# A change to a kernel

A Trainium2 kernel in raw Bass for eight cores. Each change is traced through the code before it is run; then its result is given, and at the end why.

## The inputs

From the reference program:

~~~python
D_MODEL = 1024
BATCH = 1
SEQ = 1024
DEPTH = 2
N_A_LAYERS = DEPTH // 2
N_B_LAYERS = DEPTH - N_A_LAYERS
PLE_DIM = 256
CONV_WIDTH = 31
CONV_EXPAND = 2
CONV_CH = CONV_EXPAND * D_MODEL
HEAD_DIM = 64
N_HEADS = D_MODEL // HEAD_DIM
ATTN_WIDTH = N_HEADS * HEAD_DIM
DILATION_GROUPS = ((128, 1), (512, 4), (2048, 16))
N_GROUPS = len(DILATION_GROUPS)
ROPE_THETA = 500000.0
ROPE_DIM = HEAD_DIM // 4
EPS = 1e-6
NEG_INF = -1e30
kernel_name = "yoco_conformer_dilated_hybrid"
_drawn_inputs = setup_inputs
def setup_inputs(seed: int = 0) -> dict:
    key = jax.random.key(seed)
    ks = jax.random.split(key, 20)
    f32 = jnp.float32
    def nrm(k, shape, fan_in):
        return jax.random.normal(k, shape, f32) * (fan_in ** -0.5)
    def gain(k, shape):
        return 1.0 + 0.02 * jax.random.normal(k, shape, f32)
    return {
        "x": jax.random.normal(ks[0], (BATCH, SEQ, D_MODEL), f32),
        "p": jax.random.normal(ks[1], (DEPTH, BATCH, SEQ, PLE_DIM), f32),
        "norm_g": gain(ks[2], (DEPTH, D_MODEL)),
        "w_in_a": nrm(ks[3], (N_A_LAYERS, D_MODEL, 3 * CONV_CH), D_MODEL),
        "conv_w": nrm(ks[4], (N_A_LAYERS, CONV_WIDTH, CONV_CH), CONV_WIDTH),
        "conv_b": 0.02 * jax.random.normal(ks[5], (N_A_LAYERS, CONV_CH), f32),
        "ln_g": gain(ks[6], (N_A_LAYERS, CONV_CH)),
        "ln_b": 0.02 * jax.random.normal(ks[7], (N_A_LAYERS, CONV_CH), f32),
        "w_out_a": nrm(ks[8], (N_A_LAYERS, CONV_CH, D_MODEL), CONV_CH),
        "kv_norm_g": gain(ks[9], (D_MODEL,)),
        "w_kv": nrm(ks[10], (D_MODEL, 2 * ATTN_WIDTH), D_MODEL),
        "k_norm_g": gain(ks[11], (HEAD_DIM,)),
        "w_in_b": nrm(ks[12], (N_B_LAYERS, D_MODEL, (N_GROUPS + 1) * ATTN_WIDTH), D_MODEL),
        "q_norm_g": gain(ks[13], (N_B_LAYERS, N_GROUPS, HEAD_DIM)),
        "w_out_b": nrm(ks[14], (N_B_LAYERS, ATTN_WIDTH, D_MODEL), ATTN_WIDTH),
        "ple_norm_g": gain(ks[15], (DEPTH, D_MODEL)),
        "w_ple_gate": nrm(ks[16], (DEPTH, D_MODEL, D_MODEL), D_MODEL),
        "w_ple_proj": nrm(ks[17], (DEPTH, PLE_DIM, D_MODEL), PLE_DIM),
    }
def setup_inputs(seed=0):
    import zlib
    import numpy as np
    out = dict(_drawn_inputs(seed))
    spreads = {}
    factors = {'norm_g': 6.3,
     'conv_b': 4.745,
     'ln_g': 8.0,
     'ln_b': 8.0,
     'kv_norm_g': 8.0,
     'k_norm_g': 8.0,
     'q_norm_g': 8.0,
     'ple_norm_g': 8.0}
    for name, (base, spread) in spreads.items():
        noise = np.random.default_rng([zlib.crc32(name.encode()), seed]).standard_normal(out[name].shape)
        drawn = base * np.exp(spread * noise) if base else spread * noise
        out[name] = __import__('jax').numpy.asarray(drawn.astype(out[name].dtype))
    for name, factor in factors.items():
        out[name] = (out[name] * factor).astype(out[name].dtype)
    return out
~~~

## The kernel

This version passes the check below. Parts that the changes do not touch are left out, as marked.

~~~python
from contextlib import ExitStack
import numpy as np
import concourse.bass as bass
from concourse import mybir
F32 = mybir.dt.float32
F32R = mybir.dt.float32r
BF16 = mybir.dt.bfloat16
ALU = mybir.AluOpType
ACT = mybir.ActivationFunctionType
AX = mybir.AxisListType
CORES = 8
P = 128
BANK = 512
D = 1024
S = 1024
CH = 2 * D
TAPS = 31
HEAD = 64
ROPE = HEAD // 4
PLE = 256
GROUPS = 3
# ... lines 22 to 31 left out
OWN = S // SPLIT
OTHER = NEAR // SPLIT
FAR = OWN - OTHER
NK = OWN + OTHER
# ... lines 36 to 41 left out
TOKENS = [(t, min(P, NK - t)) for t in range(0, NK, P)]
TILES = len(TOKENS)
# ... lines 44 to 67 left out
B_OUTA = 3 * CT
B_PROJ = B_OUTA + 2 * KT
B_GATE = B_PROJ + 2
B_V = B_GATE + KT
B_KQ = B_V + KT
# ... lines 73 to 79 left out
KQ = key_query_blocks()
AT_KQ = {b: B_KQ + n for n, b in enumerate(KQ)}
BLOCKS = B_KQ + len(KQ)
RAWS, PARTS = 3, 4
ACT_HI = list(range(3 * CT + 2 * LEAD)) + [AT_KQ[b] for b in KQ if b[0] == "q" or b[1] >= PARTS - 1]
POOL_HI = [n for n in range(BLOCKS) if n not in ACT_HI]
def with_key(n):
    before = KQ[n - PARTS - B_KQ] if n - PARTS >= B_KQ else ("k", 0)
    return before[1] if before[0] == "k" else before[2] + 3
HI_WITH_KEY = {m: [n for n in ACT_HI if B_KQ <= n <= AT_KQ["q", 1, 3] and with_key(n) == m] for m in range(PAIRS)}
# ... lines 90 to 105 left out
def build(nc, xT, xkT, p0T, p1T, vecs_in, w_in, w1_in, cs_in, qcs_in, qgain_in, ident_in, blk_in, mask_in, out):
    z_dram = nc.dram_tensor("z_dram", (CT * P, NK), F32, kind="Internal").ap()
    with ExitStack() as ctx:
        KB = 1024
        size = 207 * KB + 512
        ctx.enter_context(nc.sbuf_tensor("arena", [P, size], mybir.dt.uint8))
        base = nc.sbuf_base - size
        def at(name, shape, dt, off):
            n = int(np.prod(shape[1:])) * (2 if dt == BF16 else 4)
            assert off % 32 == 0 and off + n <= size, name
            return nc.alloc_sbuf_tensor_at(name, shape, dt, offset=base + off)
        ROW = NK * 4
        H_AT = 0
        U_AT = H_AT + KT * ROW
        Y_AT = U_AT + 64 * KB
        W_AT = Y_AT + CT * ROW
        T_AT = W_AT + (RAWS + 2 * PARTS) * 4 * KB
        H = at("H", [P, KT, NK], F32, H_AT)
        U = at("U", [P, 2 * KT, S], F32R, U_AT)
        UK = at("UK", [P, CT, NK], F32R, U_AT)
        Y = at("Y", [P, CT, NK], F32, Y_AT)
        YR = at("YR", [P, CT, NK], F32R, Y_AT)
# ... lines 128 to 132 left out
        def tail(name, shape, dt):
            off = cursor[0]
            n = int(np.prod(shape[1:])) * (2 if dt == BF16 else 4)
            cursor[0] = off + -(-n // 32) * 32
            return at(name, shape, dt, off)
# ... lines 138 to 145 left out
        r_at = cursor[0]
        R = tail("R", [P, NK], F32)
        SIG = tail("SIG", [P, S], F32)
        u1_at = cursor[0]
        TMP = tail("TMP", [P, NK], F32)
        glu_at = cursor[0]
        GLU = tail("GLU", [P, NK], F32)
        masks = tail("masks", [P, MASKS], BF16)
        cos = tail("cos", [P, NK], F32)
        sin = tail("sin", [P, NK], F32)
        qcs = tail("qcs", [P, 2 * ROPE], F32)
        qgain = tail("qgain", [P, GROUPS * P], F32)
        u1_lo_at = cursor[0]
        p0 = tail("p0", [P, PK, NK], F32)
        p1 = tail("p1", [P, PK, P], F32)
        r6 = tail("r6", [P, 3, 2 * GROUPS], F32)
        small = tail("small", [P, 16], F32)
        r_tok = tail("r_tok", [P, TILES], F32)
        linv = tail("linv", [P, 2], F32)
        hroot = tail("hroot", [P, 2], F32)
        u1 = at("u1", [P, KT, P], F32, u1_at)
        u1_lo = at("u1_lo", [P, KT, P], F32R, u1_lo_at)
        sg = at("sg", [P, 3, P], F32, u1_lo_at + KT * P * 4)
        assert KT * P <= 2 * NK and (KT + 3) * P <= PK * NK
# ... lines 170 to 173 left out
        assert (KT + 3) * S <= CT * NK
        glu = at("glu", [P, 2, SPLIT, PAD + OWN], F32, H_AT)
        prod = at("prod", [P, 2, NK], F32, H_AT + 2 * SPLIT * (PAD + OWN) * 4)
        part = at("part", [P, 2, NK], F32, H_AT + 2 * SPLIT * (PAD + OWN) * 4 + 2 * ROW)
        sum_sq = at("sum_sq", [P, NK], F32, H_AT + 2 * SPLIT * (PAD + OWN) * 4 + 4 * ROW)
        assert 2 * SPLIT * (PAD + OWN) * 4 + 5 * ROW <= KT * ROW
# ... lines 180 to 182 left out
        U_FREE = U_AT + CT * ROW
        p_hi = at("p_hi", [P, PK, NK], F32R, U_FREE)
        p_lo = at("p_lo", [P, PK, NK], F32R, U_FREE + PK * ROW)
        pp = at("pp", [P, KT, NK], F32, Y_AT)
        V_hi = at("V_hi", [P, KT, NK], F32R, Y_AT)
        V_lo = at("V_lo", [P, KT, NK], F32R, Y_AT + KT * ROW)
        gsq = at("gsq", [P, NK], F32, U_FREE)
        keys = at("keys", [P, PAIRS, NK], F32, U_AT)
        v_many = at("v_many", [P, TILES - 1, D], F32, U_FREE)
        v_last = at("v_last", [P, 1, D], F32, U_AT + KT * ROW)
        u1_hi = at("u1_hi", [P, KT, P], F32R, U_AT + KT * ROW + 4 * KB)
        K_AT = U_AT + KT * ROW + 8 * KB
        raw_g, k_square, r_k, shuf, turned_k = (
            at(n, [P, NK], F32, K_AT + j * ROW)
            for j, n in enumerate(("raw_g", "k_square", "r_k", "shuf", "turned_k")))
        assert K_AT + 5 * ROW <= U_FREE
# ... lines 199 to 208 stand in the diff
        probT = at("probT", [P, 2, TILES * P], F32, off); off += 2 * TILES * P * 4
        qT = at("qT", [P, 2, GROUPS, P], F32, off); off += 2 * GROUPS * P * 4
        otok = at("otok", [P, 2, P], F32, off); off += 2 * P * 4
        oT = at("oT", [P, PAIRS, P], F32, off); off += PAIRS * P * 4
        assert off <= W_AT
        h2 = at("h2", [P, D], F32, H_AT)
        h2_square = at("h2_square", [P, D], F32, H_AT + 4 * KB)
        hT = at("hT", [P, KT, P], F32, H_AT + 8 * KB)
        gate1 = at("gate1", [P, D], F32, H_AT + 12 * KB)
        res = at("res", [P, D], F32, H_AT + 16 * KB)
        psum = ctx.enter_context(nc.psum_tensor("psum", [P, 8 * BANK], F32))
        def bank(b, n=1):
            return psum[:, b * BANK:(b + n) * BANK]
        def halves(ap):
            return ap.rearrange("p (h n) -> p h n", h=2)
        def wide(b):
            return bank(b, 2)[:, 0:NK]
        GB, GA, GZ = bank(0, 2), bank(2, 2), bank(4, 2)
        Z_BANKS = (4, 0)
        RAW_B, RAW_A = bank(4, 2), bank(6, 2)
        CONV = (psum[:, 6 * BANK:6 * BANK + OWN], psum[:, 7 * BANK:7 * BANK + OTHER])
        ACC = [0, 6, 4]
        STAT = wide(2)
        E2 = wide(6)
        K_ACC = [ACC[0]] + [ACC[1 + m % 2] for m in range(1, PAIRS)]
        V_BANKS = [ACC[j] + h for j in range(3) for h in range(2)]
        QP = (bank(0), bank(6))
        SC = (psum[:, BANK:BANK + NEAR], psum[:, 2 * BANK:2 * BANK + G1W], psum[:, 3 * BANK:3 * BANK + G2W])
        PT = psum[:, 4 * BANK:4 * BANK + TILES * P]
        PVO = [bank(7)[:, k * HEAD:(k + 1) * HEAD] for k in range(2)]
        OT = bank(7)[:, 2 * HEAD:2 * HEAD + P]
        OUT = (bank(6), bank(0))
        EMB = bank(1, 2)
        H2_T = bank(4, 2)
        GATE1 = (bank(3), bank(7))
        def sem(name):
            return ctx.enter_context(nc.semaphore(name))
        w_in_s = [sem(f"w_in{s}") for s in range(RAWS)]
        w1_in_s = [sem(f"w1_in{s}") for s in range(SLOTS1)]
        w_hi_pool, w_hi_act, w_split, gemm_done, w1_used = (
            sem(s) for s in ("w_hi_pool", "w_hi_act", "w_split", "gemm_done", "w1_used"))
        x_in = [sem(f"x_in{k}") for k in range(KT)]
        gain_in, vecs_s, misc_in, consts, zero_set = sem("gain_in"), sem("vecs_s"), sem("misc_in"), sem("consts"), sem("zero_set")
        x_sq, x_sum, x_stat = sem("x_sq"), sem("x_sum"), sem("x_stat")
        raw_hi, raw_lo, raw_used, raw_b, raw_a, frame_used = (
            sem(s) for s in ("raw_hi", "raw_lo", "raw_used", "raw_b", "raw_a", "frame_used"))
        n_log, n_root, n_tmp, n_hi, n_lo = (sem(s) for s in ("n_log", "n_root", "n_tmp", "n_hi", "n_lo"))
        sig_ready, glu_ready, glu_pad, conv_step, y_ready = (
            sem(s) for s in ("sig_ready", "glu_ready", "glu_pad", "conv_step", "y_ready"))
        z_ready, z_stored = sem("z_ready"), sem("z_stored")
        sums_zero, part_first, prod_ready, part_add, sq_ready, sum_add, sq_add = (
            sem(s) for s in ("sums_zero", "part_first", "prod_ready", "part_add", "sq_ready", "sum_add", "sq_add"))
        ln_stat, mean_copied, ln_step, ln_log, ln_root, x_back, rope_in = (
            sem(s) for s in ("ln_stat", "mean_copied", "ln_step", "ln_log", "ln_root", "x_back", "rope_in"))
        z_back = [sem("z_back0"), sem("z_back1")]
        y_cent, y_norm, y_silu, yz_ready, yz_hi, yz_lo = (
            sem(s) for s in ("y_cent", "y_norm", "y_silu", "yz_ready", "yz_hi", "yz_lo"))
        h_mix, h_sq, h_sum, h_stat = sem("h_mix"), sem("h_sq"), sem("h_sum"), sem("h_stat")
        p_high, p_low, proj_part, pp_ready = sem("p_high"), sem("p_low"), sem("proj_part"), sem("pp_ready")
        gate_sig, gate_mul, h_gate, g_sq, g_sum, g_stat = (
            sem(s) for s in ("gate_sig", "gate_mul", "h_gate", "g_sq", "g_sum", "g_stat"))
        v_high, v_low, eps_row_set, r_turned, r_copied, k_eps = (
            sem(s) for s in ("v_high", "v_low", "eps_row_set", "r_turned", "r_copied", "k_eps"))
        v_acc, v_ready, u1_ready, u1_high, u1_low = (
            sem(s) for s in ("v_acc", "v_ready", "u1_ready", "u1_high", "u1_low"))
        k_gain, k_sq, k_stat, k_log, k_root, k_step, k_ready = (
            sem(s) for s in ("k_gain", "k_sq", "k_stat", "k_log", "k_root", "k_step", "k_ready"))
# ... lines 276 to 283 stand in the diff
            sem(s) for s in ("pt_ready", "pt_copied", "o_ready", "o_tok", "ot_ready", "ot_copied"))
        h2_ready, h2_turned, hT_ready, h2_sq, h2_log, h2_root, g1_sig, g1_mul, res_ready, out_done = (
            sem(s) for s in ("h2_ready", "h2_turned", "hT_ready", "h2_sq", "h2_log", "h2_root",
                             "g1_sig", "g1_mul", "res_ready", "out_done"))
        MISC = 7 * 16
        sq_buf = (GLU, SIG[:, 0:NK])
        gsq_buf = (GLU, gsq)
        scratch = (TMP[:, :], SIG[:, 0:NK])
        mean = SIG[:, 0:NK]
        eps_row = SIG[:, 0:NK]
        gained = (raw_g, TMP)
        def vec(col):
            return vecs[:, col:col + 1]
        def tap(par, j):
            back = TAPS - 1 - j
            near, far = PAD - back // 2, PAD - (back + 1) // 2
# ... lines 300 to 303 left out
        def pieces(ap):
            return ap[:, 0:OWN], ap[:, OWN:NK]
        def v_tile(t):
            return v_many[:, t, :] if t < TILES - 1 else v_last[:, 0, :]
        LOWEST = [[small[:, 4 * b + g:4 * b + g + 1] for g in range(GROUPS)] for b in range(2)]
# ... lines 309 to 312 left out
        def _(sp):
            for n in range(BLOCKS):
# ... lines 315 to 327 left out
                if n == PARTS:
# ... lines 329 to 331 left out
                    sp.dma_start(qcs[:, :], qcs_in).then_inc(misc_in, 16)
                    sp.dma_start(qgain[:, :], qgain_in).then_inc(misc_in, 16)
                    sp.dma_start(p0[:, :, :], p0T).then_inc(misc_in, 16)
                    sp.dma_start(p1[:, :, :], p1T).then_inc(misc_in, 16)
            for n in range(len(ORDER1)):
# ... lines 337 to 339 left out
                elif n < SLOTS1:
                    sp.wait_ge(gemm_done, BLOCKS)
# ... lines 342 to 345 left out
        def _(pool):
# ... lines 347 to 349 left out
            def split(n):
                pool.wait_ge(w_in_s[n % RAWS], (n // RAWS + 1) * 16)
                if n >= PARTS:
                    pool.wait_ge(gemm_done, n - PARTS + 1)
                pool.tensor_tensor(zero[:, 1:2], zero[:, 0:1], zero[:, 0:1], ALU.add)
# ... lines 355 to 365 left out
            def add_products(c, lo, hi):
                for k in range(lo, hi):
# ... lines 368 to 373 left out
                    pool.tensor_tensor(part[:, c % 2, :], part[:, c % 2, :], prod[:, g % 2, :],
                                       ALU.add).then_inc(part_add, 1)
            def add_channel(c):
# ... lines 377 to 379 left out
                pool.tensor_tensor(sum_y[:, :], sum_y[:, :], Y[:, c, :], ALU.add).then_inc(sum_add, 1)
# ... lines 381 to 383 left out
                pool.tensor_tensor(sum_sq[:, :], sum_sq[:, :], R[:, :], ALU.add).then_inc(sq_add, 1)
# ... lines 385 to 416 left out
            for k in range(PK):
                low(B_OUTA + PARTS + k)
                pool.tensor_tensor(zero[:, 1:2], zero[:, 0:1], zero[:, 0:1], ALU.add)
# ... lines 420 to 431 left out
        def _(pe):
            U_hi, U_lo = U[:, 0:KT, :], U[:, KT:2 * KT, :]
            UK_hi, UK_lo = UK[:, 0:KT, :], UK[:, KT:2 * KT, :]
            def whole(ap):
                return [(ap[:, h * BANK:(h + 1) * BANK], h * BANK, BANK) for h in range(2)]
            def slots(ap):
                return [(ap[:, 0:OWN], 0, OWN), (ap[:, S - OTHER:S], OWN, OTHER)]
            def dense(ap):
                return [(ap[:, 0:OWN], 0, OWN), (ap[:, OWN:NK], OWN, OTHER)]
            def product(acc, n, wk, x_hi, x_lo, cut, start, stop):
                cols = slice(wk * P, wk * P + P)
                parts = ((W_hi, x_hi), (W_hi, x_lo), (W_lo, x_hi))
                for j, (w, x) in enumerate(parts):
                    for xs, to, n_cols in cut(x):
                        last = pe.matmul(acc[:, to:to + n_cols], w[:, n % PARTS, cols], xs,
                                         start=start and j == 0, stop=stop and j == 2)
                return last
            def gemm(n, acc, hi, lo, cut, start=True, stop=True, ready=None, shift=0, each=None):
                pe.wait_ge(w_split, n + 1)
                for k in range(KT):
                    if ready is not None:
                        pe.wait_ge(ready[0], ready[1] + k + 1)
                    last = product(acc, n, k, hi[:, k + shift, :], lo[:, k + shift, :], cut,
# ... lines 455 to 458 left out
            def add_stat(lhsT, squares, acc, start, stop, signal):
                n = squares.shape[-1]
                for lo, hi in ((0, BANK), (BANK, n)):
                    last = pe.matmul(acc[:, lo:hi], lhsT, squares[:, lo:hi], start=start, stop=stop,
# ... lines 463 to 470 left out
            for n, k in steps:
# ... lines 472 to 474 left out
                if k == KT - 1:
                    last.then_inc(gemm_done, 1)
# ... lines 477 to 481 left out
            for n, k in steps:
# ... lines 483 to 486 left out
                if k == KT - 1:
                    last.then_inc(gemm_done, 1)
            def z_gemm(n, acc):
                gemm(n, acc, U_hi, U_lo, slots, each=frame_used if n == Z_LAST[-1] else None).then_inc(gemm_done, 1)
            for c in range(1, CT):
                if c > 1:
                    pe.wait_ge(sig_ready, c)
                    gemm(AT0["b", c], GB, U_hi, U_lo, whole).then_inc(gemm_done, 1)
                    pe.wait_ge(glu_ready, c)
                    gemm(AT0["a", c], GA, U_hi, U_lo, whole).then_inc(gemm_done, 1)
# ... lines 497 to 511 left out
            for k in range(CT):
                pe.wait_ge(yz_lo, k + 1)
                for m in range(LEAD):
# ... lines 515 to 522 left out
                    if tile % KT == KT - 1:
                        last.then_inc(gemm_done, 1)
            for m in range(LEAD, KT):
                pe.wait_ge(h_mix, m - LEAD + 1)
                n, acc = B_OUTA + 2 * m, bank(ACC[m % 3], 2)
                gemm(n, acc, UK, YR, dense, stop=False).then_inc(gemm_done, 1)
                gemm(n + 1, acc, UK, YR, dense, start=False, shift=KT).then_inc(gemm_done, 1)
            pe.wait_ge(p_low, PK)
            for m in range(KT):
# ... lines 532 to 539 left out
                n, acc = B_PROJ + m // 4, bank(ACC[use % 3], 2)
                pe.wait_ge(w_split, n + 1)
                for k in range(PK):
                    last = product(acc, n, m % 4 * PK + k, p_hi[:, k, :], p_lo[:, k, :], dense, k == 0, k == PK - 1)
                last.then_inc(gemm_done if m % 4 == 3 else proj_part, 1)
            for m in range(KT):
# ... lines 546 to 550 left out
                gemm(B_GATE + m, bank(ACC[use % 3], 2), UK_hi, UK_lo, dense,
                     ready=(n_lo, KT) if m == 0 else None).then_inc(gemm_done, 1)
            for half in range(2):
                for kb in range(KT // 2):
                    n = B_V + half * (KT // 2) + kb
                    pe.wait_ge(w_split, n + 1)
                    for t, (t0, tn) in enumerate(TOKENS):
                        if kb == 0:
                            pe.wait_ge(*((v_ready, t + 1) if half else (gate_sig, KT - 2 + t // 2)))
                        for kk in range(2):
                            k = kb * 2 + kk
                            if half == 0 and t == 0:
                                pe.wait_ge(v_low, k + 1)
                            cols = slice(kk * BANK, (kk + 1) * BANK)
# ... lines 565 to 567 left out
                        if t == TILES - 1:
                            last.then_inc(gemm_done, 1)
                        elif kb == KT // 2 - 1:
                            last.then_inc(v_acc, 1)
                    if half == 0 and kb == 0:
                        pe.wait_ge(g_sum, KT)
                        add_stat(ones_d[:, :], R[:, :], STAT, True, True, g_stat)
                    if half == 0 and kb == KT // 2 - 2:
                        pe.wait_ge(n_root, 3)
                        pe.wait_ge(misc_in, MISC)
                        for t, (t0, tn) in enumerate(TOKENS):
                            last = pe.transpose(bank(2, 2)[0:tn, t * P:(t + 1) * P], R[:, t0:t0 + tn], ident[:, :])
                        last.then_inc(r_turned, 1)
            def key_stat(m):
                pe.wait_ge(k_eps, m + 1)
                if m:
                    pe.wait_ge(k_root, m)
                else:
                    pe.wait_ge(r_copied, 1)
                add_stat(blk[:, :], k_square[:, :], STAT, True, True, k_stat)
            def project(pair, j0, j1):
                for j in range(j0, j1):
                    n = AT_KQ["q", pair, j]
                    pe.wait_ge(w_split, n + 1)
                    for kk in range(2):
                        k = j * 2 + kk
                        cols = slice(kk * BANK, (kk + 1) * BANK)
                        for i, (x, w) in enumerate(((u1_hi, W_hi), (u1_lo, W_hi), (u1_hi, W_lo))):
                            last = pe.matmul(QP[pair % 2], x[:, k, :], w[:, n % PARTS, cols],
                                             start=k == 0 and i == 0, stop=k == KT - 1 and i == 2)
                    last.then_inc(gemm_done, 1)
            for m in range(PAIRS):
                if m >= 3:
                    pe.wait_ge(k_sq, m - 1)
                else:
                    pe.wait_ge(v_ready, TILES + V_BANKS.index(K_ACC[m]) + 2)
                gemm(AT_KQ["k", m], bank(K_ACC[m], 2), V_hi, V_lo, dense).then_inc(gemm_done, 1)
                if m:
                    key_stat(m - 1)
                if ("q", 0, m - 2) in AT_KQ:
                    if m == 2:
                        pe.wait_ge(u1_low, 1)
                        pe.wait_ge(k_sq, 1)
                    project(0, m - 2, m - 1)
            pe.wait_ge(k_sq, PAIRS - 1)
# ... lines 613 to 619 stand in the diff
            def scores(s):
                pair, hh = s // 2, s % 2
                rows = slice(hh * HEAD, (hh + 1) * HEAD)
                k_rows = keys[rows, pair, :]
                for g, ks in enumerate((k_rows[:, FAR:NK], k_rows[:, MID:OWN], k_rows[:, 0:OWN])):
                    if s:
                        pe.wait_ge(sc_masked, (s - 1) * GROUPS + g + 1)
                    pe.matmul(SC[g], qT[rows, pair % 2, g, :], ks, start=True, stop=True,
                              skip_group_check=True).then_inc(sc_ready, 1)
            def turn_probs(s):
                pe.wait_ge(p_sum, s + 1)
                if s:
                    pe.wait_ge(pt_copied, s)
                else:
                    pe.wait_ge(hq_ready, 1)
                for t, (t0, tn) in enumerate(TOKENS):
# ... lines 636 to 638 left out
            def weigh_values(s):
# ... lines 640 to 644 left out
                for t, (t0, tn) in enumerate(TOKENS):
                    last = pe.matmul(PVO[s % 2], probT[0:tn, s % 2, t * P:(t + 1) * P],
                                     v_tile(t)[0:tn, s * HEAD:(s + 1) * HEAD], start=t == 0, stop=t == TILES - 1,
# ... lines 648 to 654 left out
            def by_rows(x, n, accs, start, stop, parts=(0, 1)):
                loaded(n)
                for h in parts:
                    last = pe.matmul(accs[h], x, W1[:, n % SLOTS1, h * BANK:(h + 1) * BANK], start=start, stop=stop,
# ... lines 659 to 672 left out
            for s in range(HEADS):
# ... lines 674 to 692 left out
                for k, half in EARLY_OUT.get(s, ()):
                    project_out(k, (half,))
# ... lines 695 to 705 left out
            for k in range(PK):
                by_rows(p1[:, k, :], AT1["proj", k], (EMB[:, 0:BANK], EMB[:, BANK:2 * BANK]), k == 0, k == PK - 1)
# ... lines 708 to 715 left out
        def _(act):
            for k in range(0, KT, 2):
                act.dma_start(XF[:, k, :], xT[:, k, :]).then_inc(x_in[k], 16)
            def weights_hi(n):
                act.wait_ge(w_in_s[n % RAWS], (n // RAWS + 1) * 16)
                if n >= PARTS:
                    act.wait_ge(gemm_done, n - PARTS + 1)
                assert n in ACT_HI
                act.activation(W_hi[:, n % PARTS, :], W_raw[:, n % RAWS, :], ACT.Copy).then_inc(w_hi_act, 1)
            act.wait_ge(consts, 5)
            act.activation(warm[:, :], eps_d[:, 0:1], ACT.Copy)
            def raw_high(k):
                act.wait_ge(x_in[k], 16)
                act.activation(U[:, k, :], XF[:, k, :], ACT.Copy, scale=vec(V_NORM + k)).then_inc(raw_hi, 1)
# ... lines 730 to 757 left out
            def norm_hi(instance, k, dst, src):
                act.wait_ge(n_tmp, instance * KT + k + 1)
                act.activation(dst[:, k, :], src, ACT.Copy).then_inc(n_hi, 1)
            def frame_hi(k0, k1):
                for k in range(k0, k1):
                    if k < KT - 1:
                        act.wait_ge(raw_used, k + 1)
                    else:
                        act.wait_ge(gemm_done, 2)
# ... lines 767 to 774 left out
            def side_products(c, lo, hi):
                for k in range(lo, hi):
# ... lines 777 to 779 left out
                    for src, dst in zip(tap(c % 2, k), pieces(prod[:, g % 2, :])):
                        act.activation(dst, src, ACT.Copy, scale=vec(V_CW + c * TAPS + k)).then_inc(prod_ready, 1)
# ... lines 782 to 786 left out
            def z_out(n, acc):
                c = ORDER0[n][1]
                act.wait_ge(gemm_done, n + 1)
                if c:
                    act.wait_ge(z_stored, c * 16)
                act.activation(TMP[:, :], acc[:, 0:NK], ACT.Silu).then_inc(z_ready, 1)
# ... lines 793 to 812 left out
            for c in range(1, CT):
                n = AT0["b", c]
                act.wait_ge(gemm_done, n + 1)
# ... lines 816 to 845 left out
            act.activation(mean, STAT, ACT.Copy).then_inc(mean_copied, 1)
# ... lines 847 to 855 left out
            def ln_hi(c):
                act.wait_ge(yz_ready, c + 1)
                tiles = -(-(c + 1) * NK // S)
                if tiles < KT:
                    act.wait_ge(frame_used, tiles)
                else:
                    act.wait_ge(gemm_done, B_OUTA)
                act.activation(UK[:, c, :], Y[:, c, :], ACT.Copy).then_inc(yz_hi, 1)
# ... lines 864 to 886 left out
            def proj_copy(m):
                if m % 4 == 3:
                    act.wait_ge(gemm_done, B_PROJ + m // 4 + 1)
                else:
                    act.wait_ge(proj_part, m - m // 4 + 1)
                act.activation(pp[:, m, :], wide(ACC[(KT + m) % 3]), ACT.Copy).then_inc(pp_ready, 1)
# ... lines 893 to 901 left out
            def values_hi(m):
                act.activation(V_hi[:, m, :], H[:, m, :], ACT.Copy, scale=vec(V_KV + m)).then_inc(v_high, 1)
            for m in range(KT):
                act.wait_ge(gemm_done, B_GATE + m + 1)
                if m:
                    act.wait_ge(gate_mul, m)
                act.activation(SIG[:, 0:NK], wide(ACC[(2 * KT + m) % 3]), ACT.Sigmoid).then_inc(gate_sig, 1)
# ... lines 909 to 918 left out
            act.activation(r_tok[:, :], bank(2, 2)[:, 0:TILES * P:P], ACT.Copy).then_inc(r_copied, 1)
            act.wait_ge(r_copied, 1)
            for half in range(2):
                if half:
                    act.wait_ge(u1_ready, KT)
                    act.activation(u1_hi[:, :, :], u1[:, :, :], ACT.Copy).then_inc(u1_high, 1)
                for t, (t0, tn) in enumerate(TOKENS):
                    if t < TILES - 1:
                        act.wait_ge(v_acc, half * (TILES - 1) + t + 1)
                    else:
                        act.wait_ge(gemm_done, B_V + (half + 1) * (KT // 2))
                    act.activation(v_tile(t)[0:tn, half * BANK:(half + 1) * BANK], bank(V_BANKS[t])[0:tn, :],
                                   ACT.Copy, scale=r_tok[0:tn, t:t + 1]).then_inc(v_ready, 1)
            def query(pair):
                acc = QP[pair % 2]
                act.wait_ge(gemm_done, AT_KQ["q", pair, 3] + 1)
                if pair:
                    act.wait_ge(q_sum, pair)
                act.activation(qsq[:, :], acc[:, 0:GROUPS * P], ACT.Square).then_inc(q_sq, 1)
                if pair >= 3:
                    act.wait_ge(o_tok, 2 * (pair - 2))
                act.activation(sg[:, pair % 3, :], acc[:, GROUPS * P:BANK], ACT.Exp, scale=-1.0).then_inc(gate_exp, 1)
                if pair:
                    act.wait_ge(gate_ready, pair)
                act.activation(graw[:, :], acc[:, GROUPS * P:BANK], ACT.Copy).then_inc(gate_raw, 1)
            def query_weights_hi(s):
                for j in range(2):
                    n = AT_KQ.get(("q", s // 2 + 2, s % 2 * 2 + j))
                    if n in ACT_HI:
                        weights_hi(n)
            def query_log(pair):
                act.wait_ge(q_sum, pair + 1)
                r = r6[:, pair % 3, :]
                act.activation(r, r, ACT.Ln, bias=eps_d[:, 1:2]).then_inc(q_log, 1)
            def query_exp(pair):
                act.wait_ge(q_log, pair + 1)
                r = r6[:, pair % 3, :]
                act.activation(r, r, ACT.Exp, scale=-0.5).then_inc(q_root, 1)
            def query_copy(pair):
                act.wait_ge(qt_ready, pair + 1)
                act.activation(qT[:, pair % 2, :, :].rearrange("p g n -> p (g n)"), QP[pair % 2][:, 0:GROUPS * P],
                               ACT.Copy).then_inc(qt_copied, 1)
            def exps(s):
                act.wait_ge(sc_masked, GROUPS * (s + 1))
# ... lines 963 to 967 left out
            def copy_turned(s):
                act.wait_ge(pt_ready, s + 1)
                act.activation(probT[:, s % 2, :], PT, ACT.Copy).then_inc(pt_copied, 1)
            def output_copy(pair):
                act.wait_ge(ot_ready, pair + 1)
                act.activation(oT[:, pair, :], OT, ACT.Copy).then_inc(ot_copied, 1)
            for m in range(PAIRS):
                acc = wide(K_ACC[m])
                act.wait_ge(gemm_done, AT_KQ["k", m] + 1)
                if m >= 2:
                    act.wait_ge(k_step, 4 * (m - 2) + 1)
                act.activation(gained[m % 2][:, :], acc, ACT.Copy, scale=vec(V_KG)).then_inc(k_gain, 1)
                if m:
                    act.wait_ge(k_stat, m)
                act.activation(k_square[:, :], acc, ACT.Square).then_inc(k_sq, 1)
# ... lines 983 to 997 left out
            act.activation(hq[:, :], bank(4, 2), ACT.Copy).then_inc(hq_ready, 1)
# ... lines 999 to 1018 left out
            for k in range(KT):
                act.activation(hT[:, k, :], H2_T[:, k * P:(k + 1) * P], ACT.Copy,
# ... lines 1021 to 1026 left out
            for h in range(2):
                act.activation(gate1[:, h * BANK:(h + 1) * BANK], GATE1[h], ACT.Sigmoid,
                               scale=hroot[:, 1:2]).then_inc(g1_sig, 1)
            for h in range(2):
                act.wait_ge(res_ready, h + 1)
                act.dma_start(out[:, h * BANK:(h + 1) * BANK], res[:, h * BANK:(h + 1) * BANK]).then_inc(out_done, 16)
            act.wait_ge(out_done, 32)
        @block.vector
        def _(dve):
# ... lines 1036 to 1038 left out
            dve.memset(eps_d[:, 1:2], EPS * HEAD).then_inc(consts, 1)
            dve.memset(eps_d[:, 2:3], EPS * EPS).then_inc(consts, 1)
            def norm(instance, src, root, gain, buf, hi, lo, between={}):
                dve.wait_ge(n_root, instance + 1)
                done = instance * KT
                def scaled(k):
                    if k >= 2:
                        dve.wait_ge(n_lo, done + k - 1)
                    dve.scalar_tensor_tensor(out=buf[k % 2], in0=src[:, k, :], scalar=vec(gain + k), in1=root,
                                             op0=ALU.mult, op1=ALU.mult).then_inc(n_tmp, 1)
# ... lines 1049 to 1060 left out
            def raw_low(k):
                dve.wait_ge(raw_hi, k + 1)
                dve.scalar_tensor_tensor(out=U[:, KT + k, :], in0=XF[:, k, :], scalar=vec(V_NORM + k),
                                         in1=U[:, k, :].bitcast(F32), op0=ALU.mult, op1=ALU.subtract).then_inc(raw_lo, 1)
            def raw_add(k):
# ... lines 1066 to 1068 left out
                dve.tensor_tensor(R0[:, :], R0[:, :], XS[:, (k - 1) % 4, :], ALU.add).then_inc(x_sum, 1)
# ... lines 1070 to 1084 left out
            def root_b():
                dve.wait_ge(gemm_done, 1)
                dve.tensor_tensor(SIG[:, :], RAW_B, R0[:, :], ALU.mult).then_inc(raw_b, 1)
            def root_a():
                dve.wait_ge(gemm_done, 2)
                dve.tensor_tensor(filled(0), halves(RAW_A), halves(R0[:, :]), ALU.mult).then_inc(raw_a, 1)
            def gate_first():
                dve.wait_ge(raw_a, 1)
                dve.wait_ge(sig_ready, 1)
                dve.tensor_tensor(filled(0), filled(0), halves(SIG[:, :]), ALU.mult).then_inc(glu_ready, 1)
# ... lines 1095 to 1099 left out
            def gate_linear(c):
                dve.wait_ge(gemm_done, AT0["a", c] + 1)
# ... lines 1102 to 1105 left out
                dve.tensor_tensor(filled(c % 2), halves(GA), halves(SIG[:, :]), ALU.mult).then_inc(glu_ready, 1)
            def convolve(c):
# ... lines 1108 to 1112 left out
                for t in range(MAIN):
                    j = SIDE + t
                    for h, (src, acc, first, last) in enumerate(zip(
# ... lines 1116 to 1118 left out
                        step = dve.scalar_tensor_tensor(out=acc if t < MAIN - 1 else last, in0=src,
                                                        scalar=vec(V_CW + c * TAPS + j), in1=acc if t else first,
                                                        op0=ALU.mult, op1=ALU.add)
# ... lines 1122 to 1132 left out
            def ln_norm(c):
                dve.wait_ge(y_cent, c + 1)
                dve.tensor_tensor(Y[:, c, :], Y[:, c, :], STAT, ALU.mult).then_inc(y_norm, 1)
            def ln_gate(c):
                dve.wait_ge(y_silu, c + 1)
                dve.wait_ge(z_back[c % 2], (c // 2 + 1) * 16)
                dve.tensor_tensor(Y[:, c, :], Y[:, c, :], z_buf[c % 2][:, :], ALU.mult).then_inc(yz_ready, 1)
# ... lines 1140 to 1152 left out
            def add_square(m, buf, squared, signal):
                dve.wait_ge(squared, m + 1)
                if m:
                    dve.wait_ge(signal, m)
                    dve.tensor_tensor(R[:, :], R[:, :], buf[m % 2][:, :], ALU.add).then_inc(signal, 1)
# ... lines 1158 to 1160 left out
            for m in range(KT):
                dve.wait_ge(gemm_done, B_OUTA + max(2 * m + 2, 2 * LEAD))
                dve.tensor_tensor(H[:, m, :], H[:, m, :], wide(ACC[m % 3]), ALU.add).then_inc(h_mix, 1)
# ... lines 1164 to 1166 left out
            def values_low(m):
                dve.wait_ge(v_high, m + 1)
                dve.scalar_tensor_tensor(out=V_lo[:, m, :], in0=H[:, m, :], scalar=vec(V_KV + m),
                                         in1=V_hi[:, m, :].bitcast(F32), op0=ALU.mult, op1=ALU.subtract).then_inc(v_low, 1)
            norm(1, H, R[:, :], V_PLE, scratch, UK[:, 0:KT, :], UK[:, KT:2 * KT, :])
            for m in range(KT):
# ... lines 1173 to 1176 left out
                dve.tensor_tensor(TMP[:, :], SIG[:, 0:NK], pp[:, m, :], ALU.mult).then_inc(gate_mul, 1)
                dve.wait_ge(gate_mul, m + 1)
                dve.tensor_tensor(H[:, m, :], H[:, m, :], TMP[:, :], ALU.add).then_inc(h_gate, 1)
                if m:
                    add_square(m - 1, gsq_buf, g_sq, g_sum)
                    values_low(m - 1)
            add_square(KT - 1, gsq_buf, g_sq, g_sum)
            values_low(KT - 1)
            dve.wait_ge(n_root, 3)
            for k in range(KT):
                dve.scalar_tensor_tensor(out=u1[:, k, :], in0=queries(H[:, k, :]), scalar=vec(V_NORM + KT + k),
                                         in1=queries(R[:, :]), op0=ALU.mult, op1=ALU.mult).then_inc(u1_ready, 1)
            dve.wait_ge(u1_high, 1)
            dve.tensor_tensor(u1_lo[:, :, :], u1[:, :, :], u1_hi[:, :, :].bitcast(F32), ALU.subtract).then_inc(u1_low, 1)
            dve.wait_ge(misc_in, MISC)
            dve.tensor_scalar(qgain[:, :], qgain[:, :], -1.0, None, ALU.mult).then_inc(q_sign, 1)
            dve.wait_ge(rope_in, 32)
            turn = list(range(ROPE // 2, ROPE)) + list(range(ROPE // 2)) + list(range(ROPE, 32))
# ... lines 1195 to 1222 stand in the diff
                dve.wait_ge(gate_step, 2 * pair + 1)
                dve.reciprocal(g, g).then_inc(gate_step, 1)
                dve.wait_ge(gate_step, 2 * pair + 2)
                dve.wait_ge(gate_raw, pair + 1)
                dve.tensor_tensor(g, g, graw[:, :], ALU.mult).then_inc(gate_ready, 1)
            def maxima(s):
                pair, hh = s // 2, s % 2
                dve.wait_ge(q_root, pair + 1)
                if s >= 2:
                    dve.wait_ge(p_exp, s - 1)
                    dve.wait_ge(pt_ready, s - 1)
                low = 3.0e38
                for g, (to, n, mask) in enumerate(((G2W, NEAR, 0), (G2W + NEAR, G1W, NEAR), (0, G2W, NEAR + G1W))):
                    dve.wait_ge(sc_ready, s * GROUPS + g + 1)
                    if g:
                        dve.wait_ge(sc_masked, s * GROUPS + g)
                    dve.tensor_tensor_reduce(prob[:, s % 2, to:to + n], SC[g], masks[:, mask:mask + n],
                                             r6[:, pair % 3, 2 * g + hh:2 * g + hh + 1], low, ALU.add, ALU.min,
                                             LOWEST[s % 2][g]).then_inc(sc_masked, 1)
                    low = LOWEST[s % 2][g]
            def add_groups(s):
                pr = prob[:, s % 2, :]
                dve.wait_ge(p_exp, s + 1)
                dve.tensor_tensor(pr[:, MID:G2W], pr[:, MID:G2W], pr[:, G2W + NEAR:MASKS], ALU.add).then_inc(p_step, 1)
                if s >= 2:
                    dve.wait_ge(o_tok, s - 1)
                dve.reciprocal(linv[:, s % 2:s % 2 + 1], small[:, 8 + s % 2:9 + s % 2]).then_inc(l_step, 1)
                dve.wait_ge(p_step, s + 1)
                dve.tensor_tensor(pr[:, FAR:OWN], pr[:, FAR:OWN], pr[:, OWN:OWN + OTHER], ALU.add).then_inc(p_sum, 1)
            def output(s):
                pair, hh = s // 2, s % 2
                cols = slice(hh * HEAD, (hh + 1) * HEAD)
                dve.wait_ge(o_ready, s + 1)
                dve.wait_ge(l_step, s + 1)
# ... lines 1257 to 1262 stand in the diff
                for step in steps:
                    if step == 0:
                        dve.wait_ge(k_gain, m + 1)
                        dve.wait_ge(k_root, m + 1)
                        if m:
                            dve.wait_ge(k_ready, m)
                        dve.tensor_tensor(turned_k[:, :], gained[m % 2][:, :], r_k[:, :], ALU.mult).then_inc(k_step, 1)
                    elif step == 1:
                        dve.wait_ge(k_step, 4 * m + 1)
                        dve.tensor_tensor(keys[:, m, :], turned_k[:, :], cos[:, :], ALU.mult).then_inc(k_step, 1)
                        if m + 1 < PAIRS:
                            key_eps(m + 1)
                    elif step == 2:
                        dve.wait_ge(k_step, 4 * m + 1)
                        dve.stream_shuffle(shuf[:, :], turned_k[:, :], turn).then_inc(k_step, 1)
                    elif step == 3:
                        dve.wait_ge(k_step, 4 * m + 3)
                        dve.tensor_tensor(shuf[:, :], shuf[:, :], sin[:, :], ALU.mult).then_inc(k_step, 1)
                    else:
                        dve.wait_ge(k_step, 4 * m + 4)
                        dve.tensor_tensor(keys[:, m, :], keys[:, m, :], shuf[:, :], ALU.add).then_inc(k_ready, 1)
# ... lines 1284 to 1300 left out
            for h in range(2):
                cols = slice(h * BANK, (h + 1) * BANK)
                dve.tensor_tensor(h2[:, cols], OUT[h], hq[:, cols], ALU.add).then_inc(h2_ready, 1)
            for h in range(2):
                cols = slice(h * BANK, (h + 1) * BANK)
                dve.wait_ge(g1_sig, h + 1)
                dve.tensor_tensor(gate1[:, cols], gate1[:, cols], EMB[:, cols], ALU.mult).then_inc(g1_mul, 1)
                dve.wait_ge(g1_mul, h + 1)
                dve.tensor_tensor(res[:, cols], h2[:, cols], gate1[:, cols], ALU.add).then_inc(res_ready, 1)
# ... lines 1310 to 1319 left out
def kernel(x, p, norm_g, w_in_a, conv_w, conv_b, ln_g, ln_b, w_out_a, kv_norm_g, w_kv, k_norm_g,
# ... lines 1321 to 1341 left out
    wv = w_kv[:, D:2 * D].reshape(KT // 2, 2, P, 2, BANK)
    blocks += [wv[kb, :, :, half].transpose(1, 0, 2).reshape(P, S) for half in range(2) for kb in range(KT // 2)]
    w_pairs = wb.reshape(KT // 2, 2, P, GROUPS + 1, PAIRS, P)
# ... lines 1345 to 1359 left out
    qgain = np.broadcast_to(np.tile(q_norm_g[0], (1, 2)).reshape(1, GROUPS * P), (P, GROUPS * P))
    half = ROPE // 2
    inv = f(500000.0) ** (-np.arange(half, dtype=f) * f(2.0 / ROPE))
    ident = np.eye(P, dtype=f)
    blk = np.kron(np.eye(2), np.ones((HEAD, HEAD))).astype(f) / f(HEAD)
    def features(rows):
        return rows.T.reshape(-1, P, rows.shape[0]).transpose(1, 0, 2)
    shared = {"in_vecs": vecs, "in_w": w_all, "in_w1": w1_all, "in_qgain": qgain, "in_ident": ident, "in_blk": blk}
    shared = {k: np.ascontiguousarray(v) for k, v in shared.items()}
    in_maps = []
    for core in range(CORES):
        positions, keys, queries = frame(core)
        ang = np.maximum(keys, 0).astype(f)[:, None] * inv[None, :]
        cs = np.zeros((2, P, NK), f)
        cs[0] = 1.0
        for head in range(2):
            for part in range(2):
                to = slice(head * HEAD + part * half, head * HEAD + (part + 1) * half)
                cs[0, to] = np.cos(ang).T
                cs[1, to] = (np.sin(ang) if part else -np.sin(ang)).T
        qa = ang[Q0:OWN]
        qcs = np.concatenate([np.cos(qa), np.cos(qa), -np.sin(qa), np.sin(qa)], axis=1)
# ... lines 1382 to 1386 left out
        arrays = {
            "in_xT": features(take(x[0], positions)), "in_xkT": features(take(x[0], keys)),
            "in_p0T": features(take(p[0, 0], keys)), "in_p1T": features(take(p[1, 0], queries)),
            "in_cs": cs, "in_qcs": qcs, "in_masks": np.concatenate(masks, axis=1).astype(ml_dtypes.bfloat16),
# ... lines 1391 to 1401 left out
    for core in range(CORES):
        result[0, frame(core)[2]] = r.results[core]["out_h"]
    return result
~~~

## The check

Each version is built for the chip and then run in the instruction-level simulator with its race detector on. The run must end, and the outputs must be finite and agree with the reference within bounds. A version can fail by a data race, a semaphore race, a deadlock, NaN or inf, wrong values, a read of memory that it has not written, or a refusal by the build. The simulator fills memory that was never written with NaN and refuses most reads of bytes that still belong to an earlier tile. The race detector takes semaphore waits and drains, with what follows from them, as order. Queue order serves between TensorE's matmuls and transposes, except in the row-tile case below; on another engine it does not order a compute instruction's write after an earlier compute instruction's read, whatever the distance. It also counts as data races, when nothing orders them, two engines on one PSUM bank and 32-partition quadrant, reads included; two matmuls from different row tiles of one tiling mode into one bank and quadrant; and two Pool instructions in which different Q7 cores both read or both write the same 16 partitions, the cores being counted from each operand's start partition. A wait on an engine's compute instruction covers its earlier compute instructions. Most reads of SBUF or PSUM bytes last written under another tensor's name are refused, padding included.

## Change 1, to the kernel above

~~~diff
--- before.py
+++ after.py
@@ -199,10 +199,13 @@
         qsq = at("qsq", [P, GROUPS * P], F32, glu_at)
         off = r_at
         qtok = at("qtok", [P, GROUPS * P], F32, off); off += GROUPS * P * 4
-        rope_a = at("rope_a", [P, 2 * GROUPS, ROPE], F32, off); off += 2 * GROUPS * ROPE * 4
+        graw = at("graw", [P, P], F32, off); off += P * 4
         rope_b = at("rope_b", [P, 2 * GROUPS, ROPE], F32, off); off += 2 * GROUPS * ROPE * 4
-        graw = at("graw", [P, P], F32, off); off += P * 4
         assert off <= r_at + ROW
+        off = r_at + ROW + NK * 4
+        gcos = at("gcos", [P, 2 * GROUPS, ROPE], F32, off); off += 2 * GROUPS * ROPE * 4
+        gsin = at("gsin", [P, 2 * GROUPS, ROPE], F32, off); off += 2 * GROUPS * ROPE * 4
+        assert off <= u1_at
         off = Y_AT
         hq = at("hq", [P, D], F32, off); off += 4 * KB
         prob = at("prob", [P, 2, MASKS], F32, off); off += 2 * MASKS * 4
@@ -276,8 +279,8 @@
         hq_turned, hq_ready = sem("hq_turned"), sem("hq_ready")
         q_sq, q_sum, q_log, q_root, q_step, q_ready, qt_ready, qt_copied = (
             sem(s) for s in ("q_sq", "q_sum", "q_log", "q_root", "q_step", "q_ready", "qt_ready", "qt_copied"))
-        gate_exp, gate_raw, gate_step, gate_ready = (
-            sem(s) for s in ("gate_exp", "gate_raw", "gate_step", "gate_ready"))
+        gate_exp, gate_raw, gate_step, gate_ready, rope_set = (
+            sem(s) for s in ("gate_exp", "gate_raw", "gate_step", "gate_ready", "rope_set"))
         sc_ready, sc_masked, p_exp, p_step, p_sum, l_step, q_sign = (
             sem(s) for s in ("sc_ready", "sc_masked", "p_exp", "p_step", "p_sum", "l_step", "q_sign"))
         pt_ready, pt_copied, o_ready, o_tok, ot_ready, ot_copied = (
@@ -613,7 +616,7 @@
             project(1, 0, 3)
             def turn_queries(pair):
                 pe.wait_ge(gate_raw, pair + 1)
-                pe.wait_ge(q_ready, pair + 1)
+                pe.wait_ge(q_ready, 2 * (pair + 1))
                 for g in range(GROUPS):
                     last = pe.transpose(QP[pair % 2][:, g * P:(g + 1) * P], qtok[:, g * P:(g + 1) * P], ident[:, :])
                 last.then_inc(qt_ready, 1)
@@ -1195,28 +1198,32 @@
             def key_eps(m):
                 dve.wait_ge(k_sq, m + 1)
                 dve.tensor_tensor(k_square[:, :], k_square[:, :], eps_row, ALU.add).then_inc(k_eps, 1)
-            by_head = qtok[:, :].rearrange("p (h d) -> p h d", d=HEAD)
             half = ROPE // 2
+            def by_head(ap):
+                return ap[:, 0:GROUPS * P].rearrange("p (h d) -> p h d", d=HEAD)
+            def by_turn(ap):
+                return ap[:, :, 0:ROPE].rearrange("p h (t d) -> p h t d", t=2)
             def spread(ap, n):
                 return ap.unsqueeze(1).broadcast_to([P, 2 * GROUPS, n])
             def query(pair):
+                acc = QP[pair % 2]
                 dve.wait_ge(q_sq, pair + 1)
                 dve.tensor_reduce(r6[:, pair % 3, :], qsq[:, :].rearrange("p (h d) -> p h d", d=HEAD), AX.X,
                                   ALU.add).then_inc(q_sum, 1)
                 if pair:
                     dve.wait_ge(qt_ready, pair)
                 dve.wait_ge(gate_raw, pair + 1)
-                dve.wait_ge(q_sign, 1)
-                dve.tensor_tensor(qtok[:, :], QP[pair % 2][:, 0:GROUPS * P], qgain[:, :], ALU.mult).then_inc(q_step, 1)
-                dve.wait_ge(q_step, 4 * pair + 1)
-                dve.tensor_tensor(rope_a[:, :, :], by_head[:, :, 0:ROPE], spread(qcs[:, 0:ROPE], ROPE),
+                dve.wait_ge(rope_set, 3)
+                dve.tensor_tensor(by_turn(rope_b), by_turn(by_head(acc))[:, :, ::-1, :], by_turn(gsin),
                                   ALU.mult).then_inc(q_step, 1)
-                dve.tensor_tensor(rope_b[:, :, 0:half], by_head[:, :, half:ROPE],
-                                  spread(qcs[:, ROPE:ROPE + half], half), ALU.mult).then_inc(q_step, 1)
-                dve.tensor_tensor(rope_b[:, :, half:ROPE], by_head[:, :, 0:half],
-                                  spread(qcs[:, ROPE + half:2 * ROPE], half), ALU.mult).then_inc(q_step, 1)
-                dve.wait_ge(q_step, 4 * pair + 4)
-                dve.tensor_tensor(by_head[:, :, 0:ROPE], rope_a[:, :, :], rope_b[:, :, :], ALU.add).then_inc(q_ready, 1)
+                dve.tensor_tensor(by_head(qtok)[:, :, ROPE:HEAD], by_head(acc)[:, :, ROPE:HEAD],
+                                  by_head(qgain)[:, :, ROPE:HEAD], ALU.mult).then_inc(q_ready, 1)
+                dve.wait_ge(q_step, 2 * pair + 1)
+                dve.tensor_tensor(by_head(acc)[:, :, 0:ROPE], by_head(acc)[:, :, 0:ROPE], gcos[:, :, :],
+                                  ALU.mult).then_inc(q_step, 1)
+                dve.wait_ge(q_step, 2 * pair + 2)
+                dve.tensor_tensor(by_head(qtok)[:, :, 0:ROPE], by_head(acc)[:, :, 0:ROPE], rope_b[:, :, :],
+                                  ALU.add).then_inc(q_ready, 1)
                 g = sg[:, pair % 3, :]
                 dve.wait_ge(gate_exp, pair + 1)
                 dve.tensor_scalar(g, g, 1.0, None, ALU.add).then_inc(gate_step, 1)
@@ -1257,6 +1264,12 @@
                 dve.wait_ge(gate_ready, pair + 1)
                 dve.scalar_tensor_tensor(out=otok[:, pair % 2, cols], in0=PVO[s % 2], scalar=linv[:, s % 2:s % 2 + 1],
                                          in1=sg[:, pair % 3, cols], op0=ALU.mult, op1=ALU.mult).then_inc(o_tok, 1)
+            dve.wait_ge(q_sign, 1)
+            dve.tensor_tensor(gcos[:, :, :], by_head(qgain)[:, :, 0:ROPE], spread(qcs[:, 0:ROPE], ROPE),
+                              ALU.mult).then_inc(rope_set, 1)
+            for to, source, sine in ((0, half, ROPE), (half, 0, ROPE + half)):
+                dve.tensor_tensor(gsin[:, :, to:to + half], by_head(qgain)[:, :, source:source + half],
+                                  spread(qcs[:, sine:sine + half], half), ALU.mult).then_inc(rope_set, 1)
             dve.wait_ge(eps_row_set, 1)
             key_eps(0)
             def rotate(m, steps=range(5)):
~~~

### Trace

1. Diff hunks, in order.
- Tensors: `rope_a` goes. `graw` moves to just after `qtok`, with `rope_b` behind it. New `gcos` and `gsin` [P, 6, 16] start at `r_at + ROW + NK * 4`.
- Semaphores: `rope_set` is added.
- PE `turn_queries`: the wait becomes `q_ready` at `2 * (pair + 1)`.
- DVE `query`: four products and an add become a swapped product from PSUM, a pass-through product, an in-place PSUM product and an add. `q_step` counts 2 per pair and `q_ready` 2 per pair. `by_head` becomes a function and `by_turn` is new.
- DVE prologue before `key_eps(0)`: three products fill `gcos` and `gsin`, each raising `rope_set`.

2. Sizes. Scores of group 0 read `FAR:NK`, which is 2*OTHER columns and must equal NEAR, so SPLIT is 2 and OWN is 512. The line that sets NEAR is left out. The old layout needed 1536 + 384 + 384 + 512 = 2816 bytes within ROW = 4*NK, so NK is at least 704. Two banks of token columns and the other sizes fit NK = 704, with OTHER = 192. New use of R: 1536 + 512 + 384 = 2432, below 2816. The second assert: SIG starts at `r_at + ROW` and holds 4096 bytes. `gcos` begins 2816 bytes in, and 2816 + 768 = 3584, so it ends before `u1_at`. The offsets 2816 and 3200 are multiples of 32, as `at` demands. Space closes.

3. Do `gcos` and `gsin` overlap live data? They cover SIG columns 704 to 895. From the layer norm on, every printed use is `SIG[:, 0:NK]`: `mean`, `eps_row`, `scratch`, `sq_buf`, the gate sigmoid. The full-width uses are the sigmoid writes and the GLU products of layer A. Each GLU product raises `glu_ready`. The prologue comes long after the layer A results passed through PE and ACT and back to DVE by `gemm_done`, `n_root` and `u1_high`, so those accesses are ordered. `eps_row` ends at column 703. The printed lines place no other tensor there.

4. Does the moved `graw` hit a pending reader of R? It now covers R columns 384 to 511, which a query slice `queries(R[:, :])` may read on DVE for `u1`. ACT writes `graw` in `query(0)` after `wait_ge(gemm_done, AT_KQ["q", pair, 3] + 1)`. The PE products behind that count use `u1_lo`, after `wait_ge(u1_low, 1)`, and DVE makes `u1_lo` after `u1_high`, which ACT raises only after `wait_ge(u1_ready, KT)`. So all eight reads are complete. The PE transposes of R raise `r_turned`, and ACT's `r_copied` follows them. The same chain covers `rope_b` on columns 512 to 607. DVE reaches it behind `gate_raw`. No later printed line reads R.

5. Are the tables filled with valid inputs? `wait_ge(misc_in, MISC)` precedes the sign flip on DVE, so `qcs` and `qgain` have landed. `dve.wait_ge(q_sign, 1)` now stands before the three products; the flip signals that count, so it cannot block. Each `query` waits `rope_set` 3, reached only when all three are done. All other reads of `qgain` on DVE come behind the same wait. Both halves of `gsin`, columns 0:8 and 8:16, are written under its own name, and `gcos` wholly.

6. Are the values the same? Old: `rope_b[0:8] = qtok[8:16] * qcs[16:24]`, with qtok = acc * qgain. New loop, first trip: to 0, source 8, sine 16: `gsin[0:8] = qgain[8:16] * qcs[16:24]`. The second trip: to 8, source 0, sine 24. `by_turn(...)[:, :, ::-1, :]` puts acc[8:16] at t = 0 and acc[0:8] at t = 1. So rope_b[0:8] = acc[8:16]*qgain[8:16]*(-sin), equal to the old one; the other half likewise with +sin. `gcos` is qgain[0:16]*cos. Columns 16 to 63 get acc*qgain. The negated sign of `qgain` remains in all three. Only rounding order differs.

7. Operand legality. Each PSUM product has one PSUM input and one SBUF input, as the Trainium skill's PSUM page requires of VectorE, and the only PSUM write is fp32, a 4-byte dtype. The add takes acc from PSUM and `rope_b` from SBUF. The swapped operand has free dims (64, 6), (-8, 2), (1, 8): three, which fits the three 3-D patterns that the skill's scalar-operands page gives `tensor_tensor`, the partition being separate. Is a step of -8 allowed? The VectorE page counts unit step -1 among its fast modes and the SBUF page measured a backwards row step, so steps are signed. Whether the builder's slicing accepts `::-1` is not shown; start index 1 with two counts stays inside the 16 columns. All two-SBUF-input products start at partition 0.

8. Ordering inside `query`, pair 0. `gate_raw` 1 means ACT's Square, Exp and Copy of acc are over, so no other engine reads bank 0. The swapped product raises `q_step` to 1. The pass-through product writes `qtok` columns 16:64 per head and raises `q_ready` to 1. `wait_ge(q_step, 1)` protects the in-place write of acc[0:16] from the swapped read. That write raises `q_step` to 2, and `wait_ge(q_step, 2)` precedes the add, which reads acc and `rope_b`. The add raises `q_ready` to 2. The pass-through read is of disjoint acc columns, and the two `qtok` writes are disjoint.

9. Pair 3: `wait_ge(qt_ready, 3)`, then `q_step` waits 7 and 8, `q_ready` going 6 to 8. Last pair 7: waits 15 and 16, `q_ready` to 16. Does the rewrite of `rope_b` race with the previous add's read? Queue order alone would not serve. PE raises `qt_ready` p only after `wait_ge(q_ready, 2 * p)`, which includes pair p-1's add, and DVE waits that before the rewrite. This closes it for `qtok` too.

10. Could PE's `q_ready` 2*(pair+1) be met by the wrong increment? The next pair's pass-through product stands behind `qt_ready`, which comes after PE's wait. No extra increment can arrive early. DVE's direct wait on PE within `query` is for the `qt_ready` of the pair before, which PE raises before it waits for this pair's `q_ready`, so no cycle appears there.

11. Bank contention. DVE now works on acc until the add. PE next touches that bank in the transposes behind both `q_ready` increments; ACT touches it in `query_copy` behind `qt_ready`. The next pair's projection uses the other of banks 0 and 6. Scores use banks 1 to 3, turned probabilities 4 and 5, values bank 7. PE's later projection starts with `start=k == 0 and i == 0`, so DVE's write leaves no accumulation issue, as VectorE writes do not change the has_written bits.

12. Weighing. No fault was found. The riskiest new access is the in-place write of acc[0:16] in PSUM, closed by `dve.wait_ge(q_step, 2 * pair + 1)` against the swapped read and by `gate_raw` against ACT. The remaining doubts are the reversed slice in the builder and any left-out reader of the old counts. The forecast is a pass.

Verdict before the run: it passes the check (chance of passing: 86 in 100).

### Result

The version passed the check. It also gave the right result on a Trainium2 chip.

## Why change 1 passed

A near version failed with a data race:

~~~text
PsumBankConflict: PSUM bank conflict (core 0): DVE READ(psum) and the earlier Activation READ(psum) both use PSUM bank 0, partitions 0-31, and nothing orders them: the earlier instruction is Activation instruction #571 and engine DVE is only synchronized with Activation instructions through #570.
Prior Instruction I-7758 : ACT Activation out=[dt.float32@sg_84_set:[[384, 128], [1, 128]]] in=[dt.float32@psum_set+384:[[4096, 128], [1, 128]], 0, -1, 0] func=ActivationFunctionType.Exp  update:S[gate_exp]++1
[cut]
~~~

From that version to this one (the hunks that bear on the fault; 5 others are left out):

~~~diff
--- before.py
+++ after.py
@@ -238,6 +241,4 @@
         PVO = [bank(7)[:, k * HEAD:(k + 1) * HEAD] for k in range(2)]
         OT = bank(7)[:, 2 * HEAD:2 * HEAD + P]
-        ROPE_A = psum[:, 4 * BANK + TILES * P:4 * BANK + TILES * P + 2 * GROUPS * ROPE].rearrange(
-            "p (h d) -> p h d", d=ROPE)
         OUT = (bank(6), bank(0))
         EMB = bank(1, 2)
@@ -943,4 +942,7 @@
                     act.wait_ge(o_tok, 2 * (pair - 2))
                 act.activation(sg[:, pair % 3, :], acc[:, GROUPS * P:BANK], ACT.Exp, scale=-1.0).then_inc(gate_exp, 1)
+                if pair:
+                    act.wait_ge(gate_ready, pair)
+                act.activation(graw[:, :], acc[:, GROUPS * P:BANK], ACT.Copy).then_inc(gate_raw, 1)
             def query_weights_hi(s):
                 for j in range(2):
@@ -1211,13 +1213,16 @@
                 if pair:
                     dve.wait_ge(qt_ready, pair)
-                dve.wait_ge(gemm_done, AT_KQ["q", pair, 3] + 1)
+                dve.wait_ge(gate_raw, pair + 1)
                 dve.wait_ge(rope_set, 3)
-                dve.tensor_tensor(ROPE_A, by_head(acc)[:, :, 0:ROPE], gcos[:, :, :], ALU.mult).then_inc(q_step, 1)
-                dve.tensor_tensor(by_turn(rope_b), by_turn(by_head(acc)[:, :, 0:ROPE])[:, :, ::-1, :], by_turn(gsin),
+                dve.tensor_tensor(by_turn(rope_b), by_turn(by_head(acc))[:, :, ::-1, :], by_turn(gsin),
                                   ALU.mult).then_inc(q_step, 1)
                 dve.tensor_tensor(by_head(qtok)[:, :, ROPE:HEAD], by_head(acc)[:, :, ROPE:HEAD],
                                   by_head(qgain)[:, :, ROPE:HEAD], ALU.mult).then_inc(q_ready, 1)
+                dve.wait_ge(q_step, 2 * pair + 1)
+                dve.tensor_tensor(by_head(acc)[:, :, 0:ROPE], by_head(acc)[:, :, 0:ROPE], gcos[:, :, :],
+                                  ALU.mult).then_inc(q_step, 1)
                 dve.wait_ge(q_step, 2 * pair + 2)
-                dve.tensor_tensor(by_head(qtok)[:, :, 0:ROPE], ROPE_A, rope_b[:, :, :], ALU.add).then_inc(q_ready, 1)
+                dve.tensor_tensor(by_head(qtok)[:, :, 0:ROPE], by_head(acc)[:, :, 0:ROPE], rope_b[:, :, :],
+                                  ALU.add).then_inc(q_ready, 1)
                 g = sg[:, pair % 3, :]
                 dve.wait_ge(gate_exp, pair + 1)
~~~

The easiest place to break is the start of DVE's `query`, where four operations now read `acc` in PSUM and one writes it, while ACT still works through Square, Exp and Copy on the same bank. `dve.wait_ge(gate_raw, pair + 1)` keeps it right: `gate_raw` is raised by the Copy, the last of the three, and a wait on an engine's compute instruction covers its earlier compute instructions.

The near version had no such Copy, and DVE waited on `q_sq` and on `gemm_done`, neither of which covers Exp. The message fits: an ACT Exp reading `psum_set+384` in bank 0, instruction #571, with DVE synchronized only through #570, so likely the Square. The DVE instruction is not named; likely it is the `ROPE_A` product of pair 0. The deciding rule, from the stated check and the PSUM skill page, is that two engines may not use one bank and quadrant at once, two reads included.

Within DVE, `q_step` at `2 * pair + 1` keeps the in-place write behind the swapped read, and `2 * pair + 2` keeps the add behind that write. PE's `q_ready` wait at `2 * (pair + 1)` covers both `qtok` writes and, through `qt_ready`, guards the next rewrite of `rope_b`.

The trace in hindsight. The forecast was right. Step 8 decided it, with "`gate_raw` 1 means ACT's Square, Exp and Copy of acc are over"; step 9 closed the reuse across pairs. One statement in step 3 is false: its list of the full-width uses of `SIG` leaves out `root_b`, where DVE writes `SIG[:, :]`. That write is an early one on DVE, and DVE's own wait on `raw_a` in `gate_first`, raised by a later DVE instruction, covers it before the prologue, so the conclusion of step 3 stands. Recounted: the `q_step` waits for pair 3 are 7 and 8, for pair 7 they are 15 and 16, and `q_ready` ends at 16. NK of exactly 704 in steps 2 and 3 rested on left-out lines; the printed assert gives only at least 704. The step 7 doubt about `::-1` in the builder is settled by the build. The step 12 doubt about a left-out reader of the old counts did not show in the run, and the chip run gave the right result.

To carry over. When a VectorE operation on a PSUM bank is added or moved next to ScalarE reads of that bank, check that its wait covers the last ScalarE instruction on the bank, since two reads also collide. For an in-place PSUM product, check also the waits after the earlier read and before the later one.
